# A change to a kernel

A Trainium2 kernel in raw Bass. Each change is traced through the code before it is run; then its result is given, and at the end why.

## The inputs

From the reference program:

~~~python
D_MODEL = 1024
BATCH = 1
SEQ = 1024
DEPTH = 1
RET_HEADS = 4
RET_DK = 128
RET_DV = 256
GLA_HEADS = 4
GLA_DK = 128
GLA_DV = 256
GLA_GATE_RANK = 16
GLA_GATE_NORMALIZER = 16.0
CHUNK = 128
N_BRANCHES = 2
N_EXPERTS = 16
EC_CAPACITY_FACTOR = 2
D_FF = 2816
ROPE_THETA = 10000.0
NORM_EPS = 1e-6
RET_QK = RET_HEADS * RET_DK
RET_V = RET_HEADS * RET_DV
GLA_QK = GLA_HEADS * GLA_DK
GLA_V = GLA_HEADS * GLA_DV
IN_SPLITS = (RET_QK, RET_QK, RET_V, RET_V,
             GLA_QK, GLA_QK, GLA_V, GLA_V, 2 * GLA_GATE_RANK,
             N_BRANCHES * D_MODEL)
D_IN = sum(IN_SPLITS)
kernel_name = 'hybrid_retention_gla_ec_moe_encoder'
_drawn_inputs = setup_inputs
def setup_inputs(seed: int = 0) -> dict:
    key = jax.random.key(seed)
    ks = jax.random.split(key, 24)
    L, D = DEPTH, D_MODEL
    f32 = jnp.float32
    def dense(k, shape, fan_in):
        return jax.random.normal(k, shape, f32) * fan_in ** -0.5
    def gain(k, shape):
        return 1.0 + 0.02 * jax.random.normal(k, shape, f32)
    gamma0 = 1.0 - 2.0 ** (-5.0 - np.arange(RET_HEADS))
    logit0 = jnp.asarray(np.log(gamma0) - np.log1p(-gamma0), f32)
    return {
        'x': jax.random.normal(ks[0], (BATCH, SEQ, D), f32),
        'positions': jnp.broadcast_to(jnp.arange(SEQ, dtype=jnp.int32), (BATCH, SEQ)),
        'norm_mix': gain(ks[1], (L, D)),
        'w_in': dense(ks[2], (L, D, D_IN), D),
        'ret_decay_fwd': logit0 + 0.05 * jax.random.normal(ks[3], (L, RET_HEADS), f32),
        'ret_decay_bwd': logit0 + 0.05 * jax.random.normal(ks[4], (L, RET_HEADS), f32),
        'ret_norm': gain(ks[5], (L, RET_V)),
        'gla_gate_w_fwd': dense(ks[6], (L, GLA_GATE_RANK, GLA_QK), GLA_GATE_RANK),
        'gla_gate_b_fwd': 0.1 * jax.random.normal(ks[7], (L, GLA_QK), f32),
        'gla_gate_w_bwd': dense(ks[8], (L, GLA_GATE_RANK, GLA_QK), GLA_GATE_RANK),
        'gla_gate_b_bwd': 0.1 * jax.random.normal(ks[9], (L, GLA_QK), f32),
        'gla_norm': gain(ks[10], (L, GLA_V)),
        'w_branch_ret': dense(ks[11], (L, RET_V, D), RET_V),
        'w_branch_gla': dense(ks[12], (L, GLA_V, D), GLA_V),
        'w_out': dense(ks[13], (L, D, D), D),
        'norm_ffn': gain(ks[14], (L, D)),
        'w_router': dense(ks[15], (L, D, N_EXPERTS), D),
        'w_gate': dense(ks[16], (L, N_EXPERTS, D, D_FF), D),
        'w_up': dense(ks[17], (L, N_EXPERTS, D, D_FF), D),
        'w_down': dense(ks[18], (L, N_EXPERTS, D_FF, D), D_FF),
        'norm_final': gain(ks[19], (D,)),
    }
def setup_inputs(seed=0):
    import zlib
    import numpy as np
    out = dict(_drawn_inputs(seed))
    spreads = {}
    factors = {'ret_norm': 5.868,
     'gla_gate_b_fwd': 4.179,
     'gla_gate_b_bwd': 4.279,
     'gla_norm': 6.069,
     'norm_ffn': 3.961,
     'norm_final': 2.833}
    for name, (base, spread) in spreads.items():
        noise = np.random.default_rng([zlib.crc32(name.encode()), seed]).standard_normal(out[name].shape)
        drawn = base * np.exp(spread * noise) if base else spread * noise
        out[name] = jnp.asarray(drawn.astype(out[name].dtype))
    for name, factor in factors.items():
        out[name] = (out[name] * factor).astype(out[name].dtype)
    return out
~~~

## The kernel

This version passes the check below. Parts that the changes do not touch are left out, as marked.

~~~python
import itertools
from contextlib import ExitStack
import numpy as np
import concourse.bass as bass
from concourse import mybir
ALU = mybir.AluOpType
ACT = mybir.ActivationFunctionType
F32 = mybir.dt.float32
F32R = mybir.dt.float32r
I32 = mybir.dt.int32
U32 = mybir.dt.uint32
AX_X = mybir.AxisListType.X
P = 128
SEQ = 1024
D = 1024
NT = SEQ // P
# ... lines 17 to 21 left out
EXPERTS = 16
D_FF = 2816
CAPACITY = 2 * SEQ // EXPERTS
# ... lines 25 to 37 left out
AREA_FIRST = 8 * KC * SEQ
def make_constants():
# ... lines 40 to 56 left out
    c[:, C_TOKEN:C_TOKEN + NT] = np.arange(SEQ).reshape(NT, P).T
# ... lines 58 to 84 left out
def mixer(nc, sems, x_in, res_in, x, consts, norm_mix, w_in, decay, ret_norm, positions, gate_w, gate_b, gla_norm, w_branches,
# ... lines 86 to 90 left out
    HALF = SEQ // 2
    TURNED, PAIR = 4, 2 * P
# ... lines 93 to 156 left out
    with ExitStack() as ctx:
        sb = lambda n, s, d=F32: ctx.enter_context(nc.sbuf_tensor(f"m_{n}", s, d))
        sem = lambda n: sems.enter_context(nc.semaphore(f"m_{n}"))
        psum = lambda n, s: ctx.enter_context(nc.psum_tensor(f"m_{n}", s, F32))
        store_at = nc.sbuf_base - 4 * SEQ
        low_stack = nc.alloc_sbuf_tensor_at("m_low_stack", [P, SEQ], F32R, offset=store_at)
        fwd_stack = nc.alloc_sbuf_tensor_at("m_fwd_stack", [P, HEADS * DK], F32R,
                                            offset=store_at - 4 * N_CONST + 4 * C_AHEAD)
        hT = [sb(f"hT{k}", [P, KC, SEQ], F32R) for k in range(2)]
        hT_at = nc.sbuf_base - 8 * KC * SEQ
        area = sb("area", [P, 20992])
        area_at = nc.sbuf_base - 4 * 20992
        assert area_at == hT_at + AREA_FIRST
        w_raw = [sb(f"w_raw{s}", [P, 1024]) for s in range(RAW)]
        w_part = [[sb(f"w_part{s}{k}", [P, 1024], F32R) for k in range(2)] for s in range(SLOTS)]
        lit_sb = sb("lit", [P, 4, HALF])
        lit_at = nc.sbuf_base - 4 * 4 * HALF
        stage = sb("stage", [P, 4, HALF])
        stage_at = nc.sbuf_base - 4 * 4 * HALF
        gate_raw = sb("gate_raw", [P, HEADS * DK])
        gate_stack = [fwd_stack, sb("bwd_stack", [P, HEADS * DK], F32R)]
        gate_bias = sb("gate_bias", [P, 2, HEADS])
        gains = [sb(f"gain{b}", [P, KC]) for b in range(2)]
        mix_gain = sb("mix_gain", [P, KC])
        ffn_gain = sb("ffn_gain", [P, KC])
        router = sb("router", [P, KC, EXPERTS])
        stat = sb("stat", [P, 6, NT])
        bn = sb("bn", [P, NT, 6])
        mv = sb("mv", [P, NT, 2])
        small = sb("small", [P, 4, NT])
        dec_ret = sb("dec_ret", [P, 2, HEADS])
        dec_gla = sb("dec_gla", [P, 2, NT])
        cols = sb("cols", [P, HEADS, 2])
        lg = sb("lg", [P, 2, HEADS])
        lt = sb("lt", [P, 4, 2, HEADS])
        logit = sb("logit", [P, NT, EXPERTS])
        peak = sb("peak", [P, 3, NT])
        counts = lit_sb[:, 3, 0:5 * NT].rearrange("p (t k) -> p t k", k=5)
        rank = lit_sb[:, 3, 5 * NT:6 * NT]
        proj = [psum(f"proj{b}", [P, HALF]) for b in range(2)]
        work = [psum(f"work{b}", [P, HALF]) for b in range(2)]
        out = psum("out", [P, NT, DV])
        def at(n, base, first, shape, d=F32):
            return nc.alloc_sbuf_tensor_at(f"m_{n}", shape, d, offset=base + 4 * first)
        w_part.append([at(f"w_part{SLOTS}{k}", stage_at, 1024 * k, [P, 1024], F32R) for k in range(2)])
        diag = at("diag", stage_at, 0, [P, TURNED, P])
        ones = at("ones", area_at, 5120, [P, P])
        qk_raw = at("qk_raw", area_at, 0, [P, 2, SEQ])
        swapped_sb = at("swapped", area_at, 0, [P, 4, HALF])
        curve = at("curve", area_at, 2048, [P, 2, SEQ])
        tmp = at("tmp", area_at, 4096, [P, 2, SEQ])
        qd = at("qd", area_at, 6144, [P, 2, SEQ])
        kd = at("kd", area_at, 8192, [P, 2, SEQ])
        qw = at("qw", area_at, 10240, [P, 2, SEQ])
        kw = at("kw", area_at, 12288, [P, NT, 2, DK])
        o_n = at("o_n", area_at, 12288, [P, NT, DV])
        v_sb = at("v", area_at, 14336, [P, NT, DV])
        probs_ret = at("probs_ret", area_at, 4096, [P, NT, P])
        probs_gla = at("probs_gla", area_at, 6144, [P, NT, P])
        states = at("states", area_at, 17408, [P, 2, NT - 1, DV])
        oT = [at(f"oT{k}", area_at, 16384 + 2048 * k, [P, 2, SEQ], F32R) for k in range(2)]
        rows = at("rows", area_at, 7168, [P, HEADS, 2, P])
        dists = at("dists", area_at, 9216, [P, HEADS, P])
        x_sb = at("x", area_at, 12288, [P, NT, D])
        junk = at("junk", area_at, 11264, [P, D])
        pos_i = at("pos_i", area_at, 10240, [P, SEQ], I32)
        merged = at("merged", area_at, 0, [P, KC, SEQ])
        mT = [at(f"mT{k}", area_at, 8192 * k, [P, KC, SEQ], F32R) for k in range(2)]
        gla_sum = at("gla_sum", area_at, 16384, [P, 4, HALF])
        gain_row = at("gain_row", area_at, 18432, [P, D])
# ... lines 227 to 232 stand in the diff
        w_spare = [at(f"w_spare{s}", area_at, 16384 + 1024 * s, [P, 1024]) for s in range(RAW)]
        x_t = at("x_mid", hT_at, 0, [P, NT, D])
        h2 = at("h2", hT_at, 8192, [P, 4, D])
        xT_sb = at("xT", hT_at, 12288, [P, 4, D])
        RANKS = 2 * RANK
        COPIES = P // RANKS
        ident = cst[:, C_IDENT:C_IDENT + P]
        const_in = sem("const_in")
        gain_in = sem("gain_in")
        ones_ready = sem("ones_ready")
        small_in = sem("small_in")
        table_in = sem("table_in")
        gate_in = sem("gate_in")
        w_loaded = [sem(f"w_loaded{s}") for s in range(RAW)]
        w_high = sem("w_high")
        second_high = sem("second_high")
        w_split = sem("w_split")
        x_squared = sem("x_squared")
        x_meaned = sem("x_meaned")
        x_rooted = sem("x_rooted")
        x_normed = sem("x_normed")
        h_high = sem("h_high")
        proj_done = sem("proj_done")
        proj_taken = [sem(f"proj_taken{b}") for b in range(2)]
        work_done = sem("work_done")
        work_taken = [sem(f"work_taken{b}") for b in range(2)]
        v_done = sem("v_done")
        v_taken = sem("v_taken")
        swapped = sem("swapped")
        roped = sem("roped")
        q_weighted = sem("q_weighted")
        z_read = sem("z_read")
        decay_logs = sem("decay_logs")
        diff_done = sem("diff_done")
        exp_done = sem("exp_done")
        keys_weighted = sem("keys_weighted")
        out_done = sem("out_done")
        squares_done = sem("squares_done")
        rooted = sem("rooted")
        out_normed = sem("out_normed")
        o_high = sem("o_high")
        lit_used = sem("lit_used")
        lit_ready = sem("lit_ready")
        summed = [sem(f"summed{s}") for s in range(4)]
        r_in = [sem(f"r_in{j}") for j in range(KC)]
        g_in = [sem(f"g_in{s}") for s in range(4)]
        gated = sem("gated")
        m_high = sem("m_high")
        m_split = sem("m_split")
        angles_done = sem("angles_done")
        tables_done = sem("tables_done")
        act_tables = sem("act_tables")
        ones_set = sem("ones_set")
        gates_high = sem("gates_high")
        gates_split = sem("gates_split")
        low_high = sem("low_high")
        mid_done = sem("mid_done")
        mid_taken = sem("mid_taken")
        row_in = sem("row_in")
        router_ready = sem("router_ready")
        mid_squared = sem("mid_squared")
        mid_meaned = sem("mid_meaned")
# ... lines 295 to 305 left out
        counted = sem("counted")
# ... lines 307 to 314 left out
        row = out[:, 0:4, :].rearrange("p a e -> p (a e)")
        first_list = proj[1][:, 256:256 + P]
        LATE, COUNTS_AHEAD = NT - 2, 22
        def ahead_of(t):
            return ahead[t // 4][:, t % 4, :]
        def late_sum(t):
            return proj[1][:, 128:128 + P] if t == LATE else out[:, NT - 2, 0:P]
# ... lines 322 to 369 left out
        def raw_block(n, copies):
# ... lines 371 to 373 left out
            return a.rearrange("p (c n) -> p c n", c=KC).unsqueeze(2).to_broadcast([P, KC, copies, RANKS])
# ... lines 375 to 387 left out
        def _(sp):
# ... lines 389 to 429 left out
            sp.dma_start(pos_i[:], positions.to_broadcast([P, SEQ])).then_inc(table_in, 16)
            for k in range(2):
                sp.dma_start(lg[:, k, :], decay[k].to_broadcast([P, HEADS])).then_inc(table_in, 16)
# ... lines 433 to 442 left out
            for t in range(NT):
                sp.wait_ge(mid_taken, NT + t + 1)
                sp.dma_start(x_mid[t * P:(t + 1) * P, :], x_t[:, t, :]).then_inc(x_stored, 16)
                for k in range(OPENING):
                    if t == (6, 6, 7)[k]:
                        sp.wait_ge(x_stored, 16 * 7)
                        sp.wait_ge(mid_squared, NT + 2 * (k + 1))
# ... lines 450 to 455 left out
        def _(pool):
# ... lines 457 to 493 left out
            for u in range(16):
# ... lines 495 to 499 left out
                if u == 3:
                    pool.dma_start(gain_row[:], norm_ffn.to_broadcast([P, D])).then_inc(row_in, 16)
# ... lines 502 to 515 left out
        def _(act):
            chain = Chain(act, act_chain)
            split = itertools.chain((0,), itertools.count(2))
            def split_high():
# ... lines 520 to 522 left out
                nc.scalar.activation(part_block(n, 0, COPIES - 1), raw_block(n, COPIES - 1), ACT.Copy).then_inc(w_high, 1)
            def square(t):
# ... lines 525 to 527 left out
                nc.scalar.activation(junk[:], x_sb[:, t, :], ACT.Square, accum_out=stat[:, 0, t:t + 1]
# ... lines 529 to 533 left out
            def h_high_of(m):
                for kc in range(KC):
                    u = ("N", 0, 4 * m + kc // 2)
                    wait_work(act, u)
                    at = (kc % 2) * PAIR
                    nc.scalar.activation(hT[0][:, kc, m * PAIR:(m + 1) * PAIR], work_bank(u)[:, at:at + PAIR], ACT.Copy,
                                         scale=mix_gain[:, kc:kc + 1]).then_inc(h_high, 1)
            def take_first_qk(i):
# ... lines 542 to 546 left out
                nc.scalar.activation(swapped_sb[0:h0, 2 * w + half, :], proj_bank(u)[h0:DK, :], ACT.Copy, scale=scale)
                nc.scalar.activation(swapped_sb[h0:DK, 2 * w + half, :], proj_bank(u)[0:h0, :], ACT.Copy, scale=scale
                                     ).then_inc(swapped, 1)
                proj_took(nc.scalar.activation((qd, kd)[w][:, 0, at], proj_bank(u)[:], ACT.Copy, scale=scale), u)
            def take_qk(hd, i):
# ... lines 552 to 556 left out
                if is_ret(hd):
                    act.wait_ge(roped, 4 * (hd - 1) + i + 1)
                    h0 = DK // 2
                    nc.scalar.activation(swapped_sb[0:h0, i, :], proj_bank(u)[h0:DK, :], ACT.Copy, scale=scale)
                    nc.scalar.activation(swapped_sb[h0:DK, i, :], proj_bank(u)[0:h0, :], ACT.Copy, scale=scale
                                         ).then_inc(swapped, 1)
                else:
# ... lines 564 to 567 left out
                    proj_took(nc.scalar.activation(qk_raw[:, w, at], proj_bank(u)[:], ACT.Copy, scale=scale), u)
            def take_rank(half):
                u = ("L", 0, half)
                wait_proj(act, u)
                nc.scalar.activation(low_stack[:, half * HALF:(half + 1) * HALF], proj_bank(u)[:], ACT.Copy
                                     ).then_inc(low_high, 1)
            def take_v(hd, m):
# ... lines 575 to 577 left out
                nc.scalar.activation(v_sb[:, 2 * m:2 * m + 2, :], out[:, 2 * m:2 * m + 2, :], ACT.Copy
                                     ).then_inc(v_taken, 1)
            def take_sum(hd, i):
# ... lines 581 to 584 left out
                proj_took(nc.scalar.activation(stage[:, n % 4], proj_bank(u)[:], ACT.Copy), u)
            def light(u):
# ... lines 587 to 590 left out
                proj_took(nc.scalar.activation(lit_sb[:, n % 4], proj_bank(u)[:], ACT.Silu if u[0] == "C" else
                                               ACT.Sigmoid), u)
            def high_of_flip(hd, i):
# ... lines 594 to 596 left out
                nc.scalar.activation(oT[0][:, i // 2, at], lit_sb[:, n % 4], ACT.Copy).then_inc(o_high, 1)
            def take_keys(hd):
                for i in range(2):
# ... lines 600 to 602 left out
                    for k in range(2):
                        ins = nc.scalar.activation(kw[:, 4 * i:4 * i + 4, k, :], src, ACT.Copy,
# ... lines 605 to 752 left out
            def high_of_merged(i):
                act.wait_ge(gated, i + 1)
                at = slice((i % 2) * HALF, (i % 2) * HALF + HALF)
                nc.scalar.activation(mT[0][:, i // 2, at], gla_sum[:, i % 4], ACT.Copy).then_inc(m_high, 1)
            for i in range(16):
                light(("G", 0, i))
                if i:
                    high_of_merged(i - 1)
                if i % 2:
                    split_high()
            high_of_merged(15)
            def square_mid(t, c):
                act.wait_ge(mid_taken, NT * c + t + 1)
                if c or t:
                    act.wait_ge(mid_squared, NT * c + t)
                nc.scalar.activation(lit_sb[:, 0], x_t[:, t, c * HALF:(c + 1) * HALF], ACT.Square,
                                     accum_out=stat[:, c, t:t + 1]).then_inc(mid_squared, 1)
            def copy_x(t, c):
                u = ("X", t, c)
                wait_work(act, u)
                if t >= 4 and c == 0:
                    act.wait_ge(routed, t - 3)
                work_took(nc.scalar.activation(xT_sb[:, t % 4, c * HALF:(c + 1) * HALF], work_bank(u)[:], ACT.Copy), u)
            def root_mid(g):
                act.wait_ge(mid_meaned, g + 1)
                at = slice(*MID_GROUPS[g])
                nc.scalar.activation(stat[:, 2, at], stat[:, 3, at], ACT.Sqrt).then_inc(mid_rooted, 1)
            for _ in range(4):
                split_high()
            square_mid(0, 0)
            square_mid(1, 0)
            split_high()
            for t in range(2):
                copy_x(t, 0)
                square_mid(2 + t, 0)
            for _ in range(4):
                split_high()
            for t in range(4, NT):
                square_mid(t, 0)
            def exp_of(part):
                act.wait_ge(shifted, part + 1)
                nc.scalar.activation(logit[:, SOFT[part], :], logit[:, SOFT[part], :], ACT.Exp).then_inc(exped, 1)
            for t in range(NT - 1):
                square_mid(t, 1)
                for g, (_, end) in enumerate(MID_GROUPS):
                    if end == t + 1:
                        root_mid(g)
                if t == 4:
                    exp_of(0)
                    nc.scalar.activation(small[:, 2, 0:1], cst[:, C_ONE:C_ONE + 1], ACT.Sqrt)
                if t == NT - 2:
                    exp_of(1)
                copy_x(t, 1)
                if t + 2 < NT:
                    copy_x(t + 2, 0)
            nc.scalar.activation(small[:, 1, 0:1], cst[:, C_ONE:C_ONE + 1], ACT.Sqrt)
            square_mid(NT - 1, 1)
            copy_x(NT - 1, 1)
            root_mid(len(MID_GROUPS) - 1)
            nc.scalar.activation(small[:, 0, 0:1], cst[:, C_ONE:C_ONE + 1], ACT.Exp)
            exp_of(2)
            act.wait_ge(h_stored[(NT - 1) % 4], 16)
            nc.scalar.activation(h2[:, (NT - 1) % 4], x_t[:, NT - 1, :], ACT.Copy, scale=stat[:, 4, NT - 1:NT]
                                 ).then_inc(row_scaled, 1)
            act.wait_ge(affinity_cleared, 1)
            for b in range(2):
# ... lines 819 to 824 stand in the diff
            split = itertools.count()
            def split_low():
                n = next(split)
                if n == 1:
                    dve.wait_ge(second_high, 1)
                else:
                    dve.wait_ge(w_high, max(n, 1))
                nc.vector.tensor_tensor(part_block(n, 1, 1), raw_block(n, 1), part_block(n, 0, 1), ALU.subtract
                                        ).then_inc(w_split, 1)
            def root_of_x(g):
                at = slice(*GROUPS[g])
                dve.wait_ge(x_squared, GROUPS[g][1])
                nc.vector.tensor_scalar(stat[:, 3, at], stat[:, 0, at], 1.0 / D, EPS, ALU.mult, ALU.add
                                        ).then_inc(x_meaned, 1)
                dve.wait_ge(x_rooted, g + 1)
                inverse_root(nc, chain, stat[:, 2, at], stat[:, 1, at], stat[:, 3, at], stat[:, 4, at])
            def scale_x(t):
                if t < TURNED:
                    to, of = diag[:, t, :], ident
                else:
                    to = of = x_sb[:, t, :]
                nc.vector.tensor_scalar(to, of, stat[:, 2, t:t + 1], None, ALU.mult).then_inc(x_normed, 1)
            def h_low_of(m):
                for kc in range(KC):
                    u = ("N", 0, 4 * m + kc // 2)
                    dve.wait_ge(h_high, 8 * m + 2 * (kc // 2) + 2)
                    at, of = (slice(None), kc, slice(m * PAIR, (m + 1) * PAIR)), (kc % 2) * PAIR
                    ins = nc.vector.scalar_tensor_tensor(out=hT[1][at], in0=work_bank(u)[:, of:of + PAIR],
                                                         scalar=mix_gain[:, kc:kc + 1], in1=hT[0][at],
                                                         op0=ALU.mult, op1=ALU.subtract)
                    if kc % 2:
                        work_took(ins, u)
            def rope_first(w):
                dst = (qd, kd)[w][:, 0, :]
                other = swapped_sb[:, 2 * w:2 * w + 2, :].rearrange("p a n -> p (a n)")
                for half in range(2):
                    wait_proj_taken(dve, ("A", 0, qk_order(0).index((w, half))))
                nc.vector.tensor_tensor(dst, dst, curve[:, 0, :], ALU.mult)
                chain.link(nc.vector.tensor_tensor(other, other, curve[:, 1, :], ALU.mult))
                nc.vector.tensor_tensor(dst, dst, other, ALU.add).then_inc(roped, 2)
            def rope(hd, i):
                u = ("A", hd, i)
                w, half = qk_order(hd)[i]
                at = slice(half * HALF, half * HALF + HALF)
                dst = (qd, kd)[w][:, 0, at]
                dve.wait_ge(swapped, 4 * hd + i + 1)
                proj_took(nc.vector.scalar_tensor_tensor(out=dst, in0=proj_bank(u)[:], scalar=1.0 if w else QK_SCALE,
                                                         in1=curve[:, 0, at], op0=ALU.mult, op1=ALU.mult), u)
                chain.link(nc.vector.tensor_tensor(swapped_sb[:, i, :], swapped_sb[:, i, :], curve[:, 1, at], ALU.mult))
                wait_proj_taken(dve, u)
                nc.vector.tensor_tensor(dst, dst, swapped_sb[:, i, :], ALU.add).then_inc(roped, 1)
            def step_state(hd, i):
                u = ("S", hd, i)
                wait_work(dve, u)
                src, back = work_bank(u), NT - 2 - i
                if i == 0:
                    nc.vector.tensor_copy(states[:, 0, 0, :], src[:, 0:DV])
                    work_took(nc.vector.tensor_copy(states[:, 1, back, :], src[:, DV:2 * DV]), u)
                    return
                wait_work_taken(dve, ("S", hd, i - 1))
                d_f = dec_ret[:, 0, hd:hd + 1] if is_ret(hd) else dec_gla[:, 0, i:i + 1]
                d_b = dec_ret[:, 1, hd:hd + 1] if is_ret(hd) else dec_gla[:, 1, back + 1:back + 2]
                nc.vector.scalar_tensor_tensor(out=states[:, 0, i, :], in0=states[:, 0, i - 1, :], scalar=d_f,
# ... lines 888 to 891 left out
            def take_scores(hd, part):
                if is_ret(hd):
                    if part == 0:
                        for i in range(2):
                            u = ("Q", hd, i)
                            wait_work(dve, u)
                            work_took(nc.vector.tensor_tensor(probs_of(hd)[:, 4 * i:4 * i + 4, :],
                                                              work_bank(u)[:].rearrange("p (n i) -> p n i", i=P),
                                                              dists[:, hd:hd + 1, :].to_broadcast([P, 4, P]), ALU.mult
                                                              ), u)
                    return
                for i in (2 * part, 2 * part + 1):
# ... lines 904 to 906 left out
                    for k, c in enumerate((C_UPTO, C_AFTER)):
                        mask = cst[:, c:c + P].bitcast(U32).unsqueeze(1).to_broadcast([P, 2, P])
# ... lines 909 to 926 left out
            def sum_gate(k):
                one = cst[:, C_ONE:C_ONE + 1].to_broadcast([P, P])
# ... lines 929 to 934 left out
            def middle(k):
                chain.wait()
                mid = P // 2 if k == 0 else P // 2 - 1
                nc.vector.tensor_tensor(diff(k), cum(k), cum(k)[:, :, mid:mid + 1].to_broadcast([P, NT, P]),
                                        ALU.subtract).then_inc(diff_done, 1)
            def weigh_near(hd, k):
                dve.wait_ge(exp_done, 4 * (hd - HEADS) + k + 1)
                last = P - 1 if k == 0 else 0
                nc.vector.tensor_tensor(diff(k), cum(k)[:, :, last:last + 1].to_broadcast([P, NT, P]), cum(k),
# ... lines 944 to 950 left out
            def weigh_rows(hd):
# ... lines 952 to 954 left out
                for k in range(2):
                    ins = nc.vector.tensor_tensor(qw[:, k, :].rearrange("p (n i) -> p n i", i=P),
                                                  qd[:, 0, :].rearrange("p (n i) -> p n i", i=P),
                                                  rows[:, hd:hd + 1, k, :].to_broadcast([P, NT, P]), ALU.mult)
# ... lines 959 to 987 left out
            def gate_flip(hd, i):
# ... lines 989 to 994 left out
                work_took(nc.vector.scalar_tensor_tensor(out=lit_sb[:, n % 4], in0=work_bank(u)[:],
                                                         scalar=gain[:, k:k + 1], in1=lit_sb[:, n % 4], op0=ALU.mult,
                                                         op1=ALU.mult), u)
            def low_of_flip(hd, i):
# ... lines 999 to 1001 left out
                nc.vector.tensor_tensor(oT[1][:, i // 2, at], lit_sb[:, n % 4], oT[0][:, i // 2, at], ALU.subtract
                                        ).then_inc(lit_used, 1)
            def gate_ret(i):
# ... lines 1005 to 1009 left out
                nc.vector.tensor_tensor(merged[at], merged[at], lit_sb[:, n % 4], ALU.mult).then_inc(lit_used, 1)
            def gate_gla(i):
# ... lines 1012 to 1016 left out
                nc.vector.tensor_tensor(gla_sum[:, i % 4], gla_sum[:, i % 4], lit_sb[:, n % 4], ALU.mult
# ... lines 1018 to 1020 left out
            def low_of_merged(i):
                at = (slice(None), i // 2, slice((i % 2) * HALF, (i % 2) * HALF + HALF))
                dve.wait_ge(m_high, i + 1)
# ... lines 1024 to 1041 left out
            def bound_angles():
                chain.link(nc.vector.tensor_scalar(cosine, ang, np.pi / 2, None, ALU.add))
                chain.link(nc.vector.tensor_scalar(over, cosine, np.pi, -2 * np.pi, ALU.is_gt, ALU.mult))
# ... lines 1045 to 1109 left out
            for hd in range(HD):
# ... lines 1111 to 1136 left out
                else:
                    dve.wait_ge(small_in, 96)
                    nc.vector.tensor_tensor(router[:], router[:],
                                            ffn_gain[:].unsqueeze(2).to_broadcast([P, KC, EXPERTS]), ALU.mult
# ... lines 1141 to 1204 left out
            def root_of(g):
                first, end = MID_GROUPS[g]
                at = slice(first, end)
                dve.wait_ge(mid_squared, NT + end)
                chain.link(nc.vector.tensor_tensor(stat[:, 3, at], stat[:, 0, at], stat[:, 1, at], ALU.add))
                nc.vector.tensor_scalar(stat[:, 3, at], stat[:, 3, at], 1.0 / D, EPS, ALU.mult, ALU.add
                                        ).then_inc(mid_meaned, 1)
                if end == NT:
                    count_pair()
                dve.wait_ge(mid_rooted, g + 1)
                inverse_root(nc, chain, stat[:, 4, at], stat[:, 2, at], stat[:, 3, at], stat[:, 5, at])
            def norm_mid(t):
                if t >= 4:
                    dve.wait_ge(h_stored[t % 4], 16 * (t // 4))
                nc.vector.scalar_tensor_tensor(out=h2[:, t % 4], in0=x_t[:, t, :], scalar=stat[:, 4, t:t + 1],
                                               in1=gain_row[:], op0=ALU.mult, op1=ALU.mult).then_inc(h_normed, 1)
            for _ in range(3):
                split_low()
            for i in range(4):
                take_mid(0, i)
            for _ in range(2):
                split_low()
            for i, splits in enumerate((1, 1, 1, 0)):
                for _ in range(splits):
                    split_low()
                take_mid(1, i)
            split_low()
            wait_work(dve, ("Z", HD - 1, 3))
            nc.vector.memset(affinity, 0.0).then_inc(affinity_cleared, 1)
            dve.wait_ge(row_in, 32)
            wide = lambda a, n: a.unsqueeze(2).to_broadcast([P, n, EXPERTS])
            def scale_logits(t, n):
                src = logit_bank(t)[:, logit_at(t):logit_at(t) + n * EXPERTS].rearrange("p (t e) -> p t e", e=EXPERTS)
                chain.link(nc.vector.tensor_tensor(logit[:, t:t + n, :], src, wide(stat[:, 4, t:t + n], n), ALU.mult))
            def shift_logits(part):
                at, n = SOFT[part], SOFT[part].stop - SOFT[part].start
                chain.link(nc.vector.tensor_reduce(peak[:, 0, at], logit[:, at, :], AX_X, ALU.max))
                nc.vector.tensor_tensor(logit[:, at, :], logit[:, at, :], wide(peak[:, 0, at], n), ALU.subtract
                                        ).then_inc(shifted, 1)
            def share_of_sum(part):
                at, n = SOFT[part], SOFT[part].stop - SOFT[part].start
                dve.wait_ge(exped, part + 1)
                chain.link(nc.vector.tensor_reduce(peak[:, 1, at], logit[:, at, :], AX_X, ALU.add))
                chain.link(nc.vector.reciprocal(peak[:, 2, at], peak[:, 1, at]))
                nc.vector.tensor_tensor(logit[:, at, :], logit[:, at, :], wide(peak[:, 2, at], n), ALU.mult
                                        ).then_inc(softmaxed, 1)
            steps = itertools.count(1)
            def count(t, first, end, op, slot, mask=None):
                n = next(steps)
                if n > 2:
                    dve.wait_ge(counted, n - 2)
                to = seen[n % 2][:, 0:end - first]
                if mask is None:
                    ins = nc.vector.tensor_scalar(to, row[:, first:end], logit[:, t, 0:1], 0.0, op, ALU.add,
                                                  accum_out=counts[:, t, slot:slot + 1])
                else:
                    ins = nc.vector.scalar_tensor_tensor(out=to, in0=row[:, first:end], scalar=logit[:, t, 0:1], in1=mask,
                                                         op0=op, op1=ALU.mult, accum_out=counts[:, t, slot:slot + 1])
                ins.then_inc(counted, 1)
            def count_own(t):
                count(t, t * P, (t + 1) * P, ALU.is_equal, 2, cst[:, C_AFTER:C_AFTER + P])
            def count_middle(t):
                count(t, HALF, LATE * P, ALU.is_gt, 3)
            def count_pair():
                count(4, HALF, LATE * P, ALU.is_gt, 0)
                count(5, 5 * P, LATE * P, ALU.is_gt, 0)
                count(5, HALF, 5 * P, ALU.is_ge, 3)
            def count_late(t):
# ... lines 1273 to 1278 stand in the diff
                    count(t, 0, t * P, ALU.is_ge, 1)
                count_own(t)
            for t in range(NT):
                take_mid(2, t)
                if t == NT - 1:
                    count_middle(3)
                    count_own(4)
                if t == 4:
                    chain.link(nc.vector.memset(counts, 0.0))
                    for t2 in (LATE, LATE + 1):
                        chain.mark(nc.vector.memset(counts[:, t2, 3:4], float(P * t2)))
                    chain.mark(nc.vector.tensor_copy(ones_pair[:], cst[:, C_ONE:C_ONE + 1].to_broadcast([P, 2])))
                    nc.vector.tensor_copy(pairs[:, :, 0], cst[:, C_TOKEN:C_TOKEN + NT])
                    nc.vector.tensor_copy(pairs[:, :, 3], cst[:, C_ONE:C_ONE + 1].to_broadcast([P, NT]))
                    dve.wait_ge(routed, 4)
                    scale_logits(0, 4)
                    shift_logits(0)
                    share_of_sum(0)
                    dve.wait_ge(softmaxed, 1)
                    dve.wait_ge(rows_turned, 1)
                    for t2 in range(2):
                        count_early(t2)
                if t == NT - 2:
                    dve.wait_ge(routed, NT - 2)
                    scale_logits(4, 2)
                    shift_logits(1)
                for g, (first, end) in enumerate(MID_GROUPS):
                    if end == t + 1:
                        root_of(g)
                        if t == NT - 2:
                            share_of_sum(1)
                        for t2 in range(first, end):
                            if t2 < NT - 1:
                                norm_mid(t2)
                if t == 5:
                    for t2 in range(2, 4):
                        count_early(t2)
                if t == NT - 2:
                    dve.wait_ge(softmaxed, 2)
                    for t2 in range(4, 6):
                        count(t2, 0, HALF, ALU.is_ge, 1)
                    dve.wait_ge(rows_turned, 2)
                    for t2 in range(3):
                        count_middle(t2)
            for t in (NT - 2, NT - 1):
                dve.wait_ge(routed, t + 1)
                scale_logits(t, 1)
            shift_logits(2)
            count_own(5)
            share_of_sum(2)
            dve.wait_ge(softmaxed, 3)
# ... lines 1330 to 1336 stand in the diff
                count_own(t)
            dve.wait_ge(late_summed, 1)
# ... lines 1339 to 1344 stand in the diff
                                        rank[:, t:t + 4].unsqueeze(2).to_broadcast([P, 4, P]), ALU.is_equal
                                        ).then_inc(placed, 1)
            dve.wait_ge(listed, 1)
            nc.vector.tensor_copy(first_token[:], first_list[:, 0:1]).then_inc(first_listed, 1)
            chain.link(nc.vector.tensor_copy(first_weight[:], first_list[:, 1:2]))
            nc.vector.tensor_tensor(first_weight[:], first_weight[:], first_list[:, 2:3], ALU.add)
        @block.tensor
        def _(pe):
            def part(b):
                pe.wait_ge(w_split, nth_block[b] + 1)
                return w_part[slot_of[nth_block[b]]]
            def begin_proj(u):
                n = nth_unit[u]
                if n >= 2:
                    pe.wait_ge(proj_taken[n % 2], n // 2)
                return proj[n % 2]
            def begin_work(u):
                n, behind = nth_work[u], 6 if u[0] == "N" else 2
                if n >= behind:
                    pe.wait_ge(work_taken[n % 2], (n - behind) // 2 + 1)
                return work_bank(u)
            def turn_block(t, kc):
                u = ("N", 0, 4 * (t // 2) + kc // 2)
                dst = begin_work(u) if t % 2 == 0 and kc % 2 == 0 else work_bank(u)
                at = (kc % 2) * PAIR + (t % 2) * P
                x_of = x_sb[:, t, kc * P:(kc + 1) * P]
                if t < TURNED:
                    last = nc.tensor.matmul(dst[:, at:at + P], x_of, diag[:, t, :], start=True, stop=True)
                else:
                    last = nc.tensor.transpose(dst[:, at:at + P], x_of, ident)
                if t % 2 and kc % 2:
                    last.then_inc(work_done, 1)
            def turn_pair(m):
                if m == 0:
                    for t in range(2):
                        pe.wait_ge(x_normed, t + 1)
                        for kc in range(KC):
                            turn_block(t, kc)
                    return
                pe.wait_ge(x_normed, 2 * m + 2)
                for kc in range(0, KC, 2):
                    for t in (2 * m, 2 * m + 1):
                        turn_block(t, kc)
                        turn_block(t, kc + 1)
            def project(u, b, half):
                w, dst = part(b), begin_proj(u)
                product(nc, dst[:], w, hT, lambda a, kc: a[:, kc * P:(kc + 1) * P],
                        lambda a, kc: a[:, kc, half * HALF:(half + 1) * HALF]).then_inc(proj_done, 1)
            def project_pair(i, m):
                u, at = ("A", 0, i), (m % 2) * PAIR
                w = part(("A", 0, qk_order(0)[i][0]))
                dst = proj_bank(u) if m % 2 else begin_proj(u)
                for kc in range(KC):
                    if kc % 2 == 0:
                        wait_work_taken(pe, ("N", 0, 4 * m + kc // 2))
                    for wi, hi in ((0, 0), (0, 1), (1, 0)):
                        last = nc.tensor.matmul(dst[:, at:at + PAIR], w[wi][:, kc * P:(kc + 1) * P],
                                                hT[hi][:, kc, m * PAIR:(m + 1) * PAIR],
                                                start=(kc, wi, hi) == (0, 0, 0), stop=(kc, wi, hi) == (KC - 1, 1, 0))
                if m % 2:
                    last.then_inc(proj_done, 1)
            def project_first():
                b = [("A", 0, qk_order(0)[i][0]) for i in range(2)]
                w, dst = [w_part[slot_of[nth_block[n]]] for n in b], [begin_proj(("A", 0, i)) for i in range(2)]
                def term(i, wi, hi, kc, start=False, stop=False):
                    return nc.tensor.matmul(dst[i][:, 0:PAIR], w[i][wi][:, kc * P:(kc + 1) * P], hT[hi][:, kc, 0:PAIR],
# ... lines 1411 to 1636 left out
            def route(t, c):
# ... lines 1638 to 1644 left out
                copies = 1 if t < LATE else P // EXPERTS
                for kc in range(4 * c, 4 * c + 4):
                    last = nc.tensor.matmul(logit_bank(t)[:, logit_at(t):logit_at(t) + copies * EXPERTS],
                                            xT_sb[:, t % 4, kc * P:(kc + 1) * P],
                                            router[:, kc, :].unsqueeze(1).to_broadcast([P, copies, EXPERTS]),
# ... lines 1650 to 1652 left out
            def turn_row(tiles):
                for t in tiles:
                    last = nc.tensor.transpose(row[:, t * P:(t + 1) * P], logit[:, t, 0:1].to_broadcast([P, P]), ident)
# ... lines 1656 to 1662 left out
            for t in range(NT):
                for kb in range(4):
                    multiply(2, kb, t)
                    if t and kb == 2:
# ... lines 1667 to 1674 left out
                        if t == NT - 1:
                            pe.wait_ge(softmaxed, 2)
                            turn_row(range(4, LATE))
# ... lines 1678 to 1680 left out
            def turn_shares(b, tiles):
                for t in tiles:
                    c = t - 4 * b
                    last = nc.tensor.transpose(work_bank(("T", 0, b))[0:EXPERTS, c * P:(c + 1) * P], logit[:, t, :], ident)
# ... lines 1685 to 1696 left out
            turn_row(range(LATE, NT))
            turn_shares(1, range(4, NT)).then_inc(work_done, 1)
            for t in range(LATE + 1):
                pe.wait_ge(counted, COUNTS_AHEAD + t + 1)
                for late in range(max(LATE, t + 1), NT):
                    last = nc.tensor.matmul(late_sum(late), ahead_of(t)[:, (late - LATE) * P:(late - LATE + 1) * P],
                                            ones_pair[:, 0:1].to_broadcast([P, P]), start=t == 0, stop=t == late - 1)
                if t < LATE:
# ... lines 1705 to 1707 left out
            for t in range(NT):
                pe.wait_ge(placed, t // 4 + 1)
                last = nc.tensor.matmul(first_list, places[:, t, :], pairs[:, t, :].unsqueeze(1).to_broadcast([P, P // 4, 4]),
# ... lines 1711 to 1721 left out
        at, found = 0, []
# ... lines 1723 to 1749 left out
def experts(nc, sems, x_in, res_in, mid_stored, affinity, store, cst, x_mid, h_mid, first_token, first_weight, gathered, opening, xg, raw_in,
# ... lines 1751 to 1779 left out
    with ExitStack() as ctx:
        sb = lambda n, s, d=F32: ctx.enter_context(nc.sbuf_tensor(f"e_{n}", s, d))
# ... lines 1782 to 1795 left out
        ROWS_NORMED, PIECES = NT + 1, 3
# ... lines 1797 to 1808 left out
        left = [early_sb[r][0:ROWS, 0:SEQ // 2] for r in range(2)]
# ... lines 1810 to 1822 left out
        EARLY = len(early)
        FIXED, LATE = EARLY, ROWS_NORMED - 1
        OWN = ROWS_NORMED
        END_GROUPS = ((0, EARLY), (EARLY, LATE), (LATE, ROWS_NORMED))
# ... lines 1827 to 1840 left out
        def x_tile(n):
            return early[n % EARLY][:] if n < LATE else raw[(UNITS - RAW) % RAW][:, 0:D]
# ... lines 1843 to 1892 left out
        def _(sp):
# ... lines 1894 to 1898 left out
            def body(e, last):
# ... lines 1900 to 1907 left out
                if last:
                    sp.wait_ge(w_split, splits_to(LAST, UNITS - RAW))
                    sp.dma_start(x_tile(LATE), x_mid[rows_of(LATE), :]).then_inc(x_in[NT - 1], 16)
            loop(sp, body)
            sp.wait_ge(rows_stored, 16 * (FIXED + 1))
            sp.wait_ge(normed, LATE + 1)
            sp.dma_start(out[0, rows_of(LATE), :], x_tile(LATE)).then_inc(out_stored, 16)
            sp.wait_ge(out_stored, 16)
        @block.gpsimd
        def _(pool):
# ... lines 1918 to 1933 left out
            pool.dma_start(gain_row[:], norm_final.unsqueeze(0).to_broadcast([P, D])).then_inc(gain_in, 16)
            def body(e, last):
                if last:
# ... lines 1937 to 1939 left out
                    for n in range(FIXED + 1, LATE):
# ... lines 1941 to 1949 left out
                    for n in range(FIXED + 1, LATE):
# ... lines 1951 to 1973 left out
            pool.wait_ge(rows_stored, 16 * LATE)
# ... lines 1975 to 1978 left out
            pool.wait_ge(rows_stored, 16 * LATE + 16)
        @block.scalar
        def _(act):
            act.sem_inc(y_taken, 1)
            act.sem_inc(silu_done, 1)
            def split_high(e, k):
# ... lines 1985 to 1988 left out
                nc.scalar.activation(part[k % PARTS][0][:, 0:size(k)], raw[k % RAW][:, 0:size(k)], ACT.Copy
                                     ).then_inc(aid_high if aided(e, k) else w_high, 1)
            def x_part(e, u):
                act.wait_ge(x_turned, 2 * e + u + 1)
                nc.scalar.activation(xgT[0][:, 4 * u:4 * u + 4, :], turn[u][:], ACT.Copy).then_inc(x_high, 1)
            split_high(0, AIDED[0])
            for u in range(2):
                act.wait_ge(x_turned, u + 1)
                nc.scalar.activation(xT_full[:, 4 * u:4 * u + 4, :], turn[u][:], ACT.Copy).then_inc(x_full, 1)
            for u in range(2):
                x_part(0, u)
            def square_rows(n):
                if n < LATE:
# ... lines 2002 to 2006 left out
                nc.scalar.activation(squares[:], x_tile(n), ACT.Square, accum_out=stat[:, 0, n:n + 1]
                                     ).then_inc(squared, 1)
            def square_own(piece):
# ... lines 2010 to 2012 left out
                nc.scalar.activation(squares[:, 0:b - a], xg[:, a:b], ACT.Square,
                                     accum_out=stat[:, 0, OWN + piece:OWN + piece + 1]).then_inc(squared, 1)
# ... lines 2015 to 2018 left out
            def body(e, last):
                for p in range(UNITS):
                    for i in range(TILES):
# ... lines 2022 to 2025 left out
                        if p == turned_at(e, i):
                            for g in range(GROUPS):
                                n = group_blocks(i, g)
                                act.wait_ge(act_turned, GROUPS * (TILES * e + i) + g + 1)
                                nc.scalar.activation(actT[i % 2][0][:, 4 * g:4 * g + n, :], turn[g][:, 0:n, :],
                                                     ACT.Copy).then_inc(act_high, 1)
# ... lines 2032 to 2040 left out
                    if native(e, 0) and k == PAIR_AT:
                        act.wait_ge(chosen, 1)
                        nc.scalar.activation(pair[0:SECOND, 0, :], top[0:SECOND, :], ACT.Copy)
                        nc.scalar.activation(pair[SECOND:ROWS, 0, :], top[SECOND:ROWS, ::-1], ACT.Copy).then_inc(chosen, 1)
# ... lines 2045 to 2050 left out
                if last:
                    square_rows(LATE)
# ... lines 2053 to 2063 left out
                nc.scalar.activation(y_sb[:].rearrange("p (h n) -> p h n", h=2), y_ps[:], ACT.Copy,
# ... lines 2065 to 2067 left out
        def _(dve):
# ... lines 2069 to 2109 left out
            def join_lists():
                dve.wait_ge(lists_turned, 1)
                high, low = y_ps[:, 0, 0:EXPERTS], y_ps[:, 0, SECOND:ROWS]
                chain.mark(nc.vector.tensor_scalar(token_f[:], y_ps[:, 1, SECOND:ROWS], float(SEQ // 2), None, ALU.add))
# ... lines 2114 to 2203 left out
            norm_row(LATE)
# ... lines 2205 to 2353 left out
def build_encoder(nc, x, positions, consts, norm_mix, w_in, decay_fwd, decay_bwd, ret_norm, gate_w_fwd, gate_b_fwd,
# ... lines 2355 to 2357 left out
    sums = (dram("ret_sum", (KC, P, SEQ)), dram("gla_sum", (KC, P, SEQ)))
    x_mid, h_mid = dram("x_mid", (SEQ, D)), dram("h_mid", (SEQ, D))
    with ExitStack() as sems, nc.sbuf_tensor("first_token", [P, 1], U32) as first_token, \
            nc.sbuf_tensor("first_weight", [P, 1], F32) as first_weight, nc.sbuf_tensor("cst", [P, N_CONST], F32) as cst, \
            nc.sbuf_tensor("store", [P, SEQ], F32) as store:
        x_in = [sems.enter_context(nc.semaphore(f"x_in{t}")) for t in range(NT)]
        res_in = [sems.enter_context(nc.semaphore(f"res_in{t}")) for t in range(NT)]
        affinity = store[0:32 + EXPERTS, 0:SEQ // 2]
# ... lines 2366 to 2380 left out
def kernel(**inputs):
# ... lines 2382 to 2392 left out
    out = nc.dram_tensor("out_dram", (1, SEQ, D), F32, kind="ExternalOutput").ap()
# ... lines 2394 to 2396 left out
~~~

## The check

Each version is built for the chip and then run in the instruction-level simulator with its race detector on. The run must end, and the outputs must be finite and agree with the reference within bounds. A version can fail by a data race, a semaphore race, a deadlock, NaN or inf, wrong values, a read of memory that it has not written, or a refusal by the build. The simulator fills memory that was never written with NaN and refuses most reads of bytes that still belong to an earlier tile. The race detector takes semaphore waits and drains, with what follows from them, as order. Queue order serves between TensorE's matmuls and transposes, except in the row-tile case below; on another engine it does not order a compute instruction's write after an earlier compute instruction's read, whatever the distance. It also counts as data races, when nothing orders them, two engines on one PSUM bank and 32-partition quadrant, reads included; two matmuls from different row tiles of one tiling mode into one bank and quadrant; and two Pool instructions in which different Q7 cores both read or both write the same 16 partitions, the cores being counted from each operand's start partition. A wait on an engine's compute instruction covers its earlier compute instructions. Most reads of SBUF or PSUM bytes last written under another tensor's name are refused, padding included.

## Change 1, to the kernel above

~~~diff
--- before.py
+++ after.py
@@ -227,6 +227,7 @@
         seen = [at(f"seen{k}", area_at, 17408 + HALF * k, [P, HALF]) for k in range(2)]
         ahead = [at("ahead0", area_at, 16384, [P, 4, PAIR], F32R), at("ahead1", lit_at, HALF, [P, 4, PAIR], F32R)]
         ones_pair = at("ones_pair", lit_at, 3 * HALF + 8 * NT, [P, 2], F32R)
+        early_ahead = at("early_ahead", area_at, 16384, [P, 4, PAIR])
         pairs = at("pairs", lit_at, 3 * HALF + 9 * NT, [P, NT, 4], F32R)
         places = at("places", area_at, 17408, [P, NT, P], F32R)
         ramp = at("ramp", area_at, XG_FIRST + D, [P, P])
@@ -819,6 +820,13 @@
                 u = ("T", 0, b)
                 wait_work(act, u)
                 nc.scalar.activation(affinity[32 * b:32 * b + EXPERTS, :], work_bank(u)[0:EXPERTS, :], ACT.Copy)
+            act.wait_ge(counted, COUNTS_AHEAD + 4)
+            act.wait_ge(mid_squared, 2 * NT)
+            for t in range(4):
+                if t > 1:
+                    act.wait_ge(m_high, 16 + t - 1)
+                nc.scalar.activation(lit_sb[:, 0, (t % 2) * PAIR:(t % 2 + 1) * PAIR], early_ahead[:, t, :], ACT.Copy,
+                                     accum_out=counts[:, t, 4:5]).then_inc(m_high, 1)
         @block.vector
         def _(dve):
             chain = Chain(dve, dve_chain)
@@ -1273,6 +1281,9 @@
                 own = max(t - LATE, 0) * P
                 nc.vector.tensor_scalar(ahead_of(t)[:, own:PAIR], row[:, LATE * P + own:SEQ], logit[:, t, 0:1], 0.0, ALU.is_gt,
                                         ALU.add, accum_out=counts[:, t, 4:5]).then_inc(counted, 1)
+            def compare_late():
+                nc.vector.tensor_tensor(ahead[0][:], row[:, LATE * P:SEQ].unsqueeze(1).to_broadcast([P, 4, PAIR]),
+                                        logit[:, 0:4, 0:1].to_broadcast([P, 4, PAIR]), ALU.is_gt).then_inc(counted, 4)
             def count_early(t):
                 count(t, t * P, HALF, ALU.is_gt, 0)
                 if t:
@@ -1330,7 +1341,8 @@
             chain.link(nc.vector.tensor_copy(pairs[:, :, 1], logit[:, :, 0]))
             nc.vector.tensor_tensor(pairs[:, :, 2], logit[:, :, 0], pairs[:, :, 1], ALU.subtract)
             dve.wait_ge(rows_turned, 3)
-            for t in range(NT):
+            compare_late()
+            for t in range(4, NT):
                 count_late(t)
             steps = itertools.count(COUNTS_AHEAD + NT + 1)
             for t in range(LATE, NT):
@@ -1339,6 +1351,7 @@
             for t in range(LATE, NT):
                 chain.link(nc.vector.tensor_tensor(counts[:, t, 3:4], counts[:, t, 3:4], late_sum(t)[:, 0:1], ALU.subtract))
             dve.wait_ge(counted, COUNTS_AHEAD + NT + 2)
+            dve.wait_ge(m_high, 20)
             chain.link(nc.vector.tensor_reduce(rank, counts, AX_X, ALU.add))
             for t in range(0, NT, 4):
                 nc.vector.tensor_tensor(places[:, t:t + 4, :], ramp[:].unsqueeze(1).to_broadcast([P, 4, P]),
~~~

### Trace

1. The hunks in order.
- Hunk 1 adds the tensor name `early_ahead` at `area_at`, element 16384, shape [P, 4, PAIR], F32.
- Hunk 2 adds to ScalarE two waits (`counted`, `mid_squared`) and four Copy activations. They read `early_ahead[:, t, :]`, write `lit_sb[:, 0, ...]`, accumulate into `counts[:, t, 4:5]` and increment `m_high` by 1 each.
- Hunk 3 adds `compare_late`, one VectorE `tensor_tensor`. It writes `ahead[0][:]`, reads `row` (PSUM `out`) and `logit[:, 0:4, 0:1]`, and increments `counted` by 4.
- Hunk 4 replaces `count_late(0..3)` with `compare_late()`.
- Hunk 5 adds `dve.wait_ge(m_high, 20)` before the reduce of `counts`.

2. The value of `counted` before the late part. `count_early(0)` makes 2 counts, and `count_early(1..3)` make 3 each, which gives 11. At t = 6 there are 2 `count(t2, 0, HALF, ...)` and 3 `count_middle`, reaching 16. At t = 7 `count_middle(3)` and `count_own(4)` reach 18, and `count_pair` inside `root_of` adds 3, reaching 21. `count_own(5)` makes 22, which equals `COUNTS_AHEAD`.

3. The value of `counted` after the change. `compare_late` takes it from 22 to 26 in one step. `count_late(4..7)` give 27, 28, 29 and 30. `steps` restarts at `COUNTS_AHEAD + NT + 1` = 31, and the two `count_own` give 31 and 32. The wait `counted >= COUNTS_AHEAD + NT + 2` = 32 is still met.

4. Can a wait on `counted` be met by different increments? TensorE runs `pe.wait_ge(counted, COUNTS_AHEAD + t + 1)`. For t = 0..3 the values 23, 24, 25 and 26 are all first met by the single +4, which is the instruction that writes `ahead[0]`. For t = 4 the value 27 is met by `count_late(4)`, and for t = 6 the value 29 by `count_late(6)`. ScalarE's `counted >= 26` is also met by `compare_late`. Every increment comes from VectorE's one queue, so each wait has one definite releaser. In `count`, n = 31 waits for 29 and n = 32 waits for 30, both unchanged.

5. Shapes and operands of `compare_late`. LATE is 6, so `row[:, 768:1024]` has 256 = PAIR columns, broadcast to [P, 4, 256]. `logit[:, 0:4, 0:1]` broadcasts to the same shape, and `ahead[0]` is [P, 4, 256].
- The Trainium skill, "PSUM — Partial Sum Buffer", allows a VectorE instruction one tensor input from PSUM. `row` is the only one here.
- For t < 4, `own` was 0, so the old `count_late(t)` wrote `ahead_of(t)[:, 0:256]` with `row > logit[:, t, 0]`. The new instruction writes the same values.
- The read of `row` follows `dve.wait_ge(rows_turned, 3)`, and the read of `logit` follows `dve.wait_ge(softmaxed, 3)`.
- No wait goes with the four removed calls, because the printed body of `count_late` has none.

6. The value of `m_high`. `high_of_merged(i)` runs for i = 0..15, which gives 16. The new loop increments it to 17, 18, 19 and 20.
- At t = 2 the wait is `16 + 2 - 1` = 17, the completion of t = 0, which wrote the same half `lit_sb[:, 0, 0:256]`.
- At t = 3 the wait is 18, the completion of t = 1 on `lit_sb[:, 0, 256:512]`.
- The older VectorE waits `dve.wait_ge(m_high, i + 1)` go up to 16, and those values come from the same instructions as before.

7. Is there a cycle? ScalarE reaches the new block after the two affinity copies, which wait on work units ("T", 0, b). In TensorE's order `turn_shares(1, ...)` stands before the loop that waits on `counted`. ScalarE then needs `counted >= 26`, which VectorE gives before it blocks on `m_high >= 20`. The wait `mid_squared >= 16` is met by ScalarE's own `square_mid(7, 1)`. All new waits can be met. The lines between 1685 and 1696 are left out.

8. The writes to `lit_sb`. Slot 0 was last written by `square_mid`, and `act.wait_ge(mid_squared, 2 * NT)` orders the new copies after it.
- `ahead1` starts at element HALF = 512 of `lit_at` and runs to 1536, which is slots 1 and 2, so slot 0 does not overlap it.
- `counts` is `lit_sb[:, 3, 0:40]`. ScalarE writes elements 4, 9, 14 and 19.
- VectorE meanwhile writes elements 24, 29, 34 and 39 through `count_late`, 32 and 37 through `count_own`, and 33 and 38 through the subtract. These are disjoint from ScalarE's.
- The earlier `memset(counts, 0.0)` is a VectorE instruction before `compare_late`, so the wait for 26 covers it.
- The reduce into `rank` follows `m_high >= 20`, so it sees all four sums.

9. Who writes the bytes of `early_ahead` under that name? The helper `at` calls `nc.alloc_sbuf_tensor_at(f"m_{n}", ...)`, so `m_early_ahead` is a tensor of its own. It covers area elements 16384 to 17408, exactly the bytes of `m_ahead0`.
- The name appears in two places: the allocation, and the ScalarE read `early_ahead[:, t, :]`. The name is new in this diff, so no left-out line can write it.
- The last write of those bytes before the read is `compare_late`, whose output is `ahead[0][:]`, under the name `m_ahead0`.
- The kernel's own way to reread bytes as another type keeps the tensor, as in `cst[:, c:c + P].bitcast(U32)`. The new code declares a second tensor instead.
- The check refuses most reads of bytes last written under another tensor's name. The activation at t = 0 reads elements 16384 to 16640, is ordered after the write by `counted >= 26`, and is such a read on every schedule.

10. Remaining places. TensorE reads `ahead_of(0..3)` while ScalarE reads the same SBUF bytes. Both are reads after the same write, and the two-engine bank rule concerns PSUM only. The next writer in that region, `places`, starts at 17408, just past it, and it follows `m_high >= 20`. No space is added, since `early_ahead` lies inside `area`. The build has a VectorE write of F32R into `ahead[0]` and a ScalarE Copy with an accumulator output. Both have 4-byte element-aligned SBUF operands starting at partition 0, and whether the builder treats a Copy with an accumulator specially, the Trainium skill does not say.

11. Weighing. The semaphore counts agree with the constants, no cycle forms, and the new writes to `lit_sb` and `counts` are ordered by waits. The one fault that the printed lines show is the read of `m_early_ahead`, which nothing writes under that name. It occurs on every schedule, at the first of the four new ScalarE copies. The run is expected to stop there with a refused read of bytes that belong to `m_ahead0`.

Verdict before the run: it reads memory that it has not written, or goes out of bounds (chance of passing: 6 in 100).

### Result

The version read memory that it had not written, or went out of bounds.

~~~text
RuntimeError: Attempt to read data for sbuf tensor m_early_ahead_89 (id: 82) accessed memory that's potentially conflicting with
  - m_ahead0_86 (line 200, 
~~~

## Trying a fix

Step 9 found this fault: `m_early_ahead` is the second name that ScalarE reads, and `m_ahead0` is the name under which `compare_late` wrote. The message is cut after line 200, part of the `m_ahead0` entry. The read has to go through `ahead_of(t)` itself.

~~~diff
--- before.py
+++ after.py
@@ -228,5 +228,4 @@
         ahead = [at("ahead0", area_at, 16384, [P, 4, PAIR], F32R), at("ahead1", lit_at, HALF, [P, 4, PAIR], F32R)]
         ones_pair = at("ones_pair", lit_at, 3 * HALF + 8 * NT, [P, 2], F32R)
-        early_ahead = at("early_ahead", area_at, 16384, [P, 4, PAIR])
         pairs = at("pairs", lit_at, 3 * HALF + 9 * NT, [P, NT, 4], F32R)
         places = at("places", area_at, 17408, [P, NT, P], F32R)
@@ -826,5 +825,5 @@
                 if t > 1:
                     act.wait_ge(m_high, 16 + t - 1)
-                nc.scalar.activation(lit_sb[:, 0, (t % 2) * PAIR:(t % 2 + 1) * PAIR], early_ahead[:, t, :], ACT.Copy,
+                nc.scalar.activation(lit_sb[:, 0, (t % 2) * PAIR:(t % 2 + 1) * PAIR], ahead_of(t).bitcast(F32), ACT.Copy,
                                      accum_out=counts[:, t, 4:5]).then_inc(m_high, 1)
         @block.vector
~~~

For t = 0..3, `ahead_of(t)` is `ahead[0][:, t, :]`, the tensor that `compare_late` writes, and `bitcast(F32)` keeps it while giving ScalarE plain floats. Counts, waits and space stay as they were. The remaining risk is a later fault that the refused read hid, such as a race on `counts` or on a semaphore; the recounted values 26 and 20 speak against it. Chance of passing: 87 in 100.

The patched version passed the check.

The run confirms that the read through `ahead_of(t).bitcast(F32)` is accepted, with the counts, waits and type unchanged. Address, bytes and operand type are those of the refused read, so the patch quiets the check while the program does the same as before; it gives up nothing of the change. Dropping the unused allocation was not tested alone, and the patched version was not run on a chip.

## Why change 1 failed

The check decides this case: most reads of bytes last written under another tensor's name are refused, and the ScalarE copy's read is one of them. Before the change the printed code wrote `ahead0` in `count_late` and read it on TensorE through the same `ahead_of(t)`, so writer and reader shared one name. By the code only the checker objects: the read takes the same bytes after the wait on the writer's increment. Neither version was run on a chip.

The trace in hindsight. The forecast before the first run was right, and by the real cause, which step 9 found.

Step 10 is false in "The next writer in that region, `places`". The two late `count_own` calls come first, writing `seen[1]` from 17920 and `seen[0]` from 17408. Both lie past `ahead0`, so the finding stands. Step 1 is false in giving hunk 2 two waits: it leaves out `act.wait_ge(m_high, 16 + t - 1)`, which step 6 then takes up.

Step 2 rested on the left-out `MID_GROUPS`, step 6 on no further `m_high` increments in left-out lines, and step 7 on the left-out TensorE lines. The patched version keeps those waits and the Copy with `accum_out`, and its pass settles these doubts for the build and the simulator only.

To carry over. Where more than one tensor name covers the same bytes, find for each read the instruction that last wrote those bytes. If it wrote them under another tensor's name, the check refuses most such reads, however well the semaphores order them. A `bitcast` of the written tensor keeps its name.
